# A change to a kernel

A Trainium2 kernel in Tile. Each change is traced through the code before it is run; then its result is given, and at the end why.

## The inputs

From the reference program:

~~~python
D_MODEL = 2048
BATCH = 1
SEQ = 256
DEPTH = 1
CONV_CH = D_MODEL
CONV_K = 3
N_HEADS = 16
N_KV_HEADS = 4
GROUP = N_HEADS // N_KV_HEADS
HEAD_DIM = 128
CMP_LEN = 32
CMP_STRIDE = 16
CMP_HIDDEN = 2 * HEAD_DIM
SLC_LEN = 64
SLC_TOPN = 16
WINDOW = 512
Q_BLOCK = 128
D_FF = 4 * D_MODEL
PLE_DIM = 256
REL_BUCKETS = 32
REL_EXACT = REL_BUCKETS // 2
REL_MAX_DIST = 4096
LN_EPS = 1e-5
NEG_INF = -1e30
FORCE_SCORE = 1e9
DN_ALPHA = (2 * DEPTH) ** 0.25
DN_BETA = (8 * DEPTH) ** -0.25
kernel_name = "hybrid_conv_nsa_gated_block"
_drawn_inputs = setup_inputs
def setup_inputs(seed: int = 0) -> dict:
    key = jax.random.key(seed)
    ks = jax.random.split(key, 24)
    f32 = jnp.float32
    n_in = sum(_in_sizes())
    kv_flat = CMP_LEN * HEAD_DIM
    def nrm(k, shape, scale):
        return jax.random.normal(k, shape, f32) * scale
    return {
        "x": nrm(ks[0], (BATCH, SEQ, D_MODEL), 1.0),
        "p": nrm(ks[1], (DEPTH, BATCH, SEQ, PLE_DIM), 1.0),
        "w_in": nrm(ks[2], (DEPTH, D_MODEL, n_in), D_MODEL ** -0.5),
        "conv_w": nrm(ks[3], (DEPTH, CONV_K, CONV_CH), CONV_K ** -0.5),
        "cmp_pe_k": nrm(ks[4], (DEPTH, CMP_LEN, HEAD_DIM), 0.1),
        "cmp_w1_k": nrm(ks[5], (DEPTH, kv_flat, CMP_HIDDEN), kv_flat ** -0.5),
        "cmp_w2_k": nrm(ks[6], (DEPTH, CMP_HIDDEN, HEAD_DIM), CMP_HIDDEN ** -0.5),
        "cmp_pe_v": nrm(ks[7], (DEPTH, CMP_LEN, HEAD_DIM), 0.1),
        "cmp_w1_v": nrm(ks[8], (DEPTH, kv_flat, CMP_HIDDEN), kv_flat ** -0.5),
        "cmp_w2_v": nrm(ks[9], (DEPTH, CMP_HIDDEN, HEAD_DIM), CMP_HIDDEN ** -0.5),
        "w_conv_out": nrm(ks[10], (DEPTH, CONV_CH, D_MODEL), CONV_CH ** -0.5),
        "w_attn_out": nrm(ks[11], (DEPTH, N_HEADS * HEAD_DIM, D_MODEL), (N_HEADS * HEAD_DIM) ** -0.5),
        "w_mix_out": nrm(ks[12], (DEPTH, D_MODEL, D_MODEL), DN_BETA * D_MODEL ** -0.5),
        "ln1_g": 1.0 + nrm(ks[13], (DEPTH, D_MODEL), 0.02),
        "ln1_b": nrm(ks[14], (DEPTH, D_MODEL), 0.02),
        "w_mlp_up": nrm(ks[15], (DEPTH, D_MODEL, D_FF), D_MODEL ** -0.5),
        "w_mlp_down": nrm(ks[16], (DEPTH, D_FF, D_MODEL), DN_BETA * D_FF ** -0.5),
        "w_ple": nrm(ks[17], (DEPTH, PLE_DIM, D_MODEL), DN_BETA * PLE_DIM ** -0.5),
        "w_ple_gate": nrm(ks[18], (DEPTH, D_MODEL, D_MODEL), D_MODEL ** -0.5),
        "ln2_g": 1.0 + nrm(ks[19], (DEPTH, D_MODEL), 0.02),
        "ln2_b": nrm(ks[20], (DEPTH, D_MODEL), 0.02),
        "rel_bias": nrm(ks[21], (REL_BUCKETS, N_HEADS), 0.5),
    }
def setup_inputs(seed=0):
    import zlib
    import numpy as np
    out = dict(_drawn_inputs(seed))
    spreads = {}
    factors = {'cmp_pe_k': 8.0,
     'cmp_w1_k': 3.63,
     'cmp_w2_k': 3.706,
     'cmp_pe_v': 7.024,
     'ln1_g': 2.72,
     'ln1_b': 2.735,
     'ln2_g': 2.912,
     'ln2_b': 2.87,
     'rel_bias': 2.74}
    for name, (base, spread) in spreads.items():
        noise = np.random.default_rng([zlib.crc32(name.encode()), seed]).standard_normal(out[name].shape)
        drawn = base * np.exp(spread * noise) if base else spread * noise
        out[name] = __import__('jax').numpy.asarray(drawn.astype(out[name].dtype))
    for name, factor in factors.items():
        out[name] = (out[name] * factor).astype(out[name].dtype)
    return out
~~~

## The kernel

This version passes the check below. Parts that the changes do not touch are left out, as marked.

~~~python
from contextlib import ExitStack, nullcontext
import numpy as np
import concourse.bass as bass
import concourse.tile as tile
from concourse import mybir
from concourse._compat import with_exitstack
from concourse.masks import make_identity
F32 = mybir.dt.float32
F32R = mybir.dt.float32r
AF = mybir.ActivationFunctionType
ALU = mybir.AluOpType
AX = mybir.AxisListType
P = 128
T = 256
NT = T // P
D = 2048
KT = D // P
DFF = 4 * D
NH, NKV, HD = 16, 4, 128
CMP_LEN, CMP_STRIDE = 32, 16
NCMP = (T - CMP_LEN) // CMP_STRIDE + 1
HID = 2 * HD
NB = 32
PLE = 256
LN_EPS = 1e-5
NEG = -1e30
ALPHA = 2.0 ** 0.25
SCALE = HD ** -0.5
GELU_C = 0.7978845608028654
LOG_STARTS = (16, 23, 32, 46, 64, 91, 128, 182)
C_BG, C_CG, C_HX, C_Q = 0, D, 2 * D, 3 * D
C_KC, C_VC, C_KS, C_VS, C_KW, C_VW = (4 * D + 512 * i for i in range(6))
C_NG = 4 * D + 512 * 6
C_MA = C_NG + 3 * NH
C_MB = C_MA + D
@with_exitstack
def block_kernel(ctx: ExitStack, tc: tile.TileContext, x, p, w_in, conv_w, cmp_pe_k, cmp_w1_k, cmp_w2_k,
# ... lines 38 to 40 left out
    x, p, w_in, conv_w, w_conv_out, w_attn_out, w_mix_out, w_mlp_up, w_mlp_down, w_ple, w_ple_gate, out = (
        a[0] for a in (x, p, w_in, conv_w, w_conv_out, w_attn_out, w_mix_out, w_mlp_up, w_mlp_down, w_ple,
                       w_ple_gate, out))
    p = p[0]
    const = ctx.enter_context(tc.tile_pool(name="const", bufs=1))
    big = ctx.enter_context(tc.tile_pool(name="big", bufs=1))
    wp = ctx.enter_context(tc.tile_pool(name="wp", bufs=1))
    dram = ctx.enter_context(tc.tile_pool(name="dram", bufs=1, space=bass.MemoryType.DRAM))
    psum = ctx.enter_context(tc.tile_pool(name="psum", bufs=1, space=bass.MemoryType.PSUM))
    def f32(ap):
        return ap.bitcast(F32)
    def after(ins):
        return tc.issue_after(ins) if ins is not None else nullcontext()
    def split(src, hi, lo):
        last_hi[0] = nc.scalar.activation(hi, src, AF.Copy).ins
        last_lo[0] = nc.vector.tensor_sub(lo, src, f32(hi)).ins
        return last_lo[0]
    last_hi, last_lo, last_whi, last_wlo, last_raw = [None], [None], [None], [None], [None]
    def on_rows(src):
        return src.rearrange("(k p) n -> p k n", p=P)
    def wchunk(src, nk, n, behind=None):
        raw = wp.tile([P, nk, n], F32, tag="raw", name="raw", bufs=4)
        last_raw[0] = nc.sync.dma_start(raw, src).ins
        hi = wp.tile([P, nk, n], F32R, tag="whi", name="whi", bufs=4)
        lo = wp.tile([P, nk, n], F32R, tag="wlo", name="wlo", bufs=3)
        low, high = behind if isinstance(behind, tuple) else (behind, None)
        with after(high):
            last_whi[0] = nc.scalar.activation(hi, raw, AF.Copy).ins
        with after(low):
            last_wlo[0] = nc.vector.tensor_sub(lo, raw, f32(hi)).ins
        return hi, lo
    def wstat(src, c0, mov, evac, r0=0, nk=4, ahead=None, behind=None, ps=None):
        apart = ps is not None
        if not apart:
            ps = [mm([P, 2, T]) for _ in range(2)]
        for k0 in range(0, KT, nk):
            hi, lo = wchunk(on_rows(src[r0 + k0 * P:r0 + (k0 + nk) * P, c0:c0 + 256]), nk, 256,
                            behind(k0 // nk) if behind is not None else None)
            if ahead is not None:
                for kk in range(nk):
                    ahead(k0 + kk)
            def high(kk, f):
                last_mm[0] = nc.tensor.matmul(
                    ps[f].rearrange("p a t -> p (a t)"), hi[:, kk, f * P:(f + 1) * P],
                    mov[:, k0 + kk].rearrange("p a t -> p (a t)"), start=(k0 + kk == 0),
                    stop=(k0 + kk == KT - 1), skip_group_check=True).ins
            def low(kk, f):
                last_mm[0] = nc.tensor.matmul(ps[f][:, 1, :], lo[:, kk, f * P:(f + 1) * P],
                                              mov[:, k0 + kk, 0, :], start=False, stop=False,
                                              skip_group_check=True).ins
            last = k0 + nk == KT
            parts_ = (low, high) if last and ahead is None or ahead is None and k0 // nk % 2 == 1 else (high, low)
            if apart:
                order = [(part, kk, f) for part in parts_ for f in range(2) for kk in range(nk)]
                if last:
                    order.sort(key=lambda o: o[2])
            else:
                order = [(part, kk, f) for part in parts_ for kk in range(nk) for f in range(2)]
            for part, kk, f in order:
                part(kk, f)
            yield
        for f in range(2 if evac is not None else 0):
            evac(f, ps[f][:, 0, :], ps[f][:, 1, :])
    def xstat(src, c0, n, sta, evac, r0=0, nkt=KT, ahead=None, behind=None, ps=None, kt0=0):
        if ps is None:
            ps = [mm([P, n]) for _ in range(NT)]
        for k2 in range(nkt // 2):
            hi, lo = wchunk(on_rows(src[r0 + k2 * 256:r0 + (k2 + 1) * 256, c0:c0 + n]), 2, n,
                            behind(k2) if behind is not None else None)
            for kk in range(2):
# ... lines 111 to 113 left out
                for t in range(NT):
                    ts = slice(t * P, (t + 1) * P)
                    nc.tensor.matmul(ps[t], sta[:, kt0 + kt, 0, ts], hi[:, kk, :], start=(kt == 0), stop=False)
                    nc.tensor.matmul(ps[t], sta[:, kt0 + kt, 1, ts], hi[:, kk, :], start=False, stop=False)
                for t in range(NT):
                    ts = slice(t * P, (t + 1) * P)
                    last_mm[0] = nc.tensor.matmul(ps[t], sta[:, kt0 + kt, 0, ts], lo[:, kk, :], start=False,
                                                  stop=(kt == nkt - 1)).ins
            yield
        for t in range(NT):
            evac(t, ps[t])
    last_mm = [None]
    shared = []
    turns_of = {"mm": 0, "sc": 0}
    def psum_tile(shape, kind):
        at = {"mm": (0, 1, 2, 3), "sc": (4, 5), "tp": (6,), "po": (7,)}[kind]
        n = turns_of.get(kind, 0)
        turns_of[kind] = n + 1
        return psum.tile(shape, F32, tag=f"b{at[n % len(at)]}", name=kind)
    def mm(shape):
        if not shared:
            return psum_tile(shape, "mm")
        shared.append(None)
        return bank((len(shared) - 2) % 4)
    def bank(i):
        return psum.tile([P, 512], F32, tag=f"b{(2, 3, 0, 1, 4, 5, 6, 7)[i]}", name="s")
    def run(*gens):
        for g in gens:
            for _ in g:
                pass
    def chain(*gens):
        for g in gens:
            yield from g
    def weave(main, places, side):
        done = 0
        for at, _ in enumerate(main):
            while done < len(places) and places[done] <= at:
                next(side, None)
                done += 1
        run(side)
    def evenly(n_side, n_main):
        return [i * n_main // n_side for i in range(n_side)]
    ident = const.tile([P, P], F32, name="ident")
    make_identity(nc, ident)
    NV = (3 + 2) * KT
    vecT = const.tile([P, NV], F32, name="vecT")
    gate = const.tile([P, NT, 3 * NH], F32, name="gate")
    mhalf = const.tile([P, 1], F32, name="mhalf")
    nc.gpsimd.memset(mhalf, -0.5)
    mhalf1 = const.tile([P, 1], F32, name="mhalf1")
    X = big.tile([P, KT, 2, T], F32R, tag="X", name="xT")
    O1 = big.tile([P, 2, 8 * T], F32, tag="O", name="O1")
    craw = O1[:, 0].rearrange("p (i h t) -> p i h t", i=2, h=NKV)
    turns = ("tp", "sc", "po", "sc")
    def transposed(nat, kt, behind=None):
        if shared:
            tp = bank(5 + kt // 2 % 3).rearrange("p (k t) -> p k t", k=2)
        else:
            tp = psum_tile([P, 2, T], turns[kt // 2 % len(turns)])
        with after(behind):
            for k in range(2):
                for t in range(NT):
                    nc.tensor.transpose(tp[:, k, t * P:(t + 1) * P], nat[:, t, (kt + k) * P:(kt + k + 1) * P],
                                        ident)
        return tp
    def add_to(dst):
        def evac(f, a, b):
            nc.scalar.activation(dst[:, f, :], a, AF.Copy)
            nc.vector.tensor_add(dst[:, f, :], dst[:, f, :], b)
        return evac
    def split_to(pool, put):
        def evac(f, a, b):
            m = pool.tile([P, T], F32, tag="ev", name="ev")
            nc.scalar.activation(m, a, AF.Copy)
            nc.vector.tensor_add(m, m, b)
            split(m, *put(f))
        return evac
    def back(a, first, *dims):
        return bass.AP(tensor=a.tensor, offset=a.offset + first, ap=[list(a.ap[0])] + [list(d) for d in dims])
    att = ctx.enter_context(ExitStack())
    ap = att.enter_context(tc.tile_pool(name="att", bufs=2))
    KN = 4 * P + 16
    AT = {(0, 1): 0, (0, 0): P, (1, 0): 2 * P, (2, 0): 3 * P, (1, 1): 3 * P + 16}
    kT = ap.tile([P, NKV, 2, KN], F32R, name="kT", bufs=1)
    vn = ap.tile([P, 2, NT, 2, 512], F32R, name="vn", bufs=1)
    vst = ap.tile([P, NKV, 2, HD], F32R, name="vst", bufs=1)
    rm = ap.tile([P, 4], F32, name="rm", bufs=1)
    pc = ap.tile([P, NT, 2, 4, 16], F32R, name="pc", bufs=1)
    rd = dram.tile([NH, 384], F32, name="rd")
    with tc.tile_pool(name="front", bufs=1) as fp:
        xnat = big.tile([P, NT, D], F32, tag="B", name="xnat")
        def x_load(kt):
            nc.sync.dma_start(xnat[:, :, kt * P:(kt + 2) * P],
                              x[:, kt * P:(kt + 2) * P].rearrange("(t p) d -> p t d", p=P))
        x_split = []
        def x_turn(kt):
            tp = transposed(xnat, kt, last_mm[0])
            low = split(tp, X[:, kt:kt + 2, 0, :], X[:, kt:kt + 2, 1, :])
            x_split.append((low, last_hi[0]))
        def x_ahead(kt):
            if kt % 2 == 0 and kt + 2 < KT:
                x_load(kt + 2)
                x_turn(kt + 2)
        warm = fp.tile([P, 1], F32, name="warm")
        nc.scalar.activation(warm, mhalf, AF.Copy)
        x_load(0)
        idle = X[:, KT - 1].rearrange("p a t -> p (a t)")
        nc.vector.memset(f32(idle), 0.0)
        for _ in range(3):
            pw = psum_tile([P, 512], "po")
            last_mm[0] = nc.tensor.matmul(pw, idle[:, :P], idle, start=True, stop=True).ins
        x_turn(0)
        run(wstat(w_in, C_KC, X, add_to(craw[:, 0, 0:2]), nk=2, ahead=x_ahead, behind=lambda k: x_split[k]))
        vecs = fp.tile([NV, P], F32, name="vecs")
        nc.gpsimd.dma_start(vecs[:3 * KT, :], conv_w.rearrange("k (c p) -> (k c) p", p=P))
        nc.gpsimd.dma_start(vecs[3 * KT:4 * KT, :], ln1_g.rearrange("o (c p) -> (o c) p", p=P))
        nc.gpsimd.dma_start(vecs[4 * KT:, :], ln1_b.rearrange("o (c p) -> (o c) p", p=P))
        tp = psum_tile([P, NV], "tp")
        with after(last_mm[0]):
            nc.tensor.transpose(tp, vecs, ident[:NV, :NV])
        nc.vector.tensor_copy(vecT, tp)
        tab = fp.tile([NB + 1, NH], F32, name="tab")
        nc.vector.memset(tab, NEG)
        nc.gpsimd.dma_start(tab[:NB, :], rel_bias)
        oh = ap.tile([NB + 1, 384], F32, tag="s1", name="oh")
        nc.gpsimd.dma_start(oh, onehot)
        nc.gpsimd.dma_start(rm, rowmask)
        pr = psum_tile([NH, 384], "sc")
        with after(last_mm[0]):
            nc.tensor.matmul(pr, tab, oh, start=True, stop=True)
        rv = ap.tile([NH, 384], F32, tag="s1", name="rv")
        nc.scalar.activation(rv, pr, AF.Copy)
        nc.gpsimd.dma_start(rd, rv)
        pn = fp.tile([CMP_LEN, 2, HD], F32, name="pn")
        peT = fp.tile([P, 2, CMP_LEN], F32, name="peT")
        tp = psum_tile([P, 2, CMP_LEN], "tp")
        for i, pe in enumerate((cmp_pe_k, cmp_pe_v)):
            nc.gpsimd.dma_start(pn[:, i, :], pe[0])
            with after(last_mm[0]):
                nc.tensor.transpose(tp[:, i, :], pn[:, i, :], ident[:CMP_LEN, :CMP_LEN])
        nc.vector.tensor_copy(peT, tp)
        run(wstat(w_in, C_KC + 256, X, add_to(craw[:, 0, 2:4])))
        nb = NKV * NCMP
        blk = big.tile([P, 2, CMP_LEN, 2, NKV * NCMP], F32R, tag="B", name="blk")
        craw_v = [wstat(w_in, C_VC + 256 * h, X, add_to(craw[:, 1, 2 * h:2 * h + 2])) for h in range(2)]
        def blocks(i):
            r = craw[:, i]
            bk = O1[:, 1, :CMP_LEN * nb].rearrange("p (l h c) -> p l h c", l=CMP_LEN, h=NKV)
            for h in range(NKV):
                view = bass.AP(tensor=r.tensor, offset=r.offset + T * h,
                               ap=[list(r.ap[0]), [1, CMP_LEN], [CMP_STRIDE, NCMP]])
                with after(last_wlo[0]):
                    nc.vector.tensor_tensor(bk[:, :, h, :], view,
                                            peT[:, i, :, None].to_broadcast([P, CMP_LEN, NCMP]), op=ALU.add)
                hs_ = slice(h * NCMP, (h + 1) * NCMP)
                split(bk[:, :, h, :], blk[:, i, :, 0, hs_], blk[:, i, :, 1, hs_])
                yield
        def compress(i, w1, w2):
            w2s = fp.tile([P, 2, HD], F32, tag="w2s", name="w2s")
            nc.gpsimd.dma_start(w2s, w2[0].rearrange("(e p) d -> p e d", p=P))
            ph = psum_tile([2 * nb, HID], "po")
            for l4 in range(CMP_LEN // 4):
                hi, lo = wchunk(on_rows(w1[0][l4 * 512:(l4 + 1) * 512, :]), 4, HID)
                for part in (hi, lo):
                    for k in range(4):
                        l = 4 * l4 + k
                        nc.tensor.matmul(ph, blk[:, i, l].rearrange("p a n -> p (a n)"), part[:, k, :],
                                         start=(part is hi and l == 0), stop=(part is lo and l == CMP_LEN - 1))
                if i == 0 and l4 >= 4:
                    next(blocks_v)
                yield
            hs = fp.tile([2 * nb, HID], F32, tag="hs", name="hs")
            nc.scalar.activation(hs, ph, AF.Copy)
            yield
            tp = psum_tile([P, 2, 2, 64], "tp")
            for e in range(2):
                nc.tensor.transpose(tp[:, e].rearrange("p a n -> p (a n)")[:, :2 * nb],
                                    hs[:, e * P:(e + 1) * P], ident[:2 * nb, :2 * nb])
            both = tp.rearrange("p e a n -> p e (a n)")
            g0 = fp.tile([P, 2, nb], F32, tag="g0", name="g0")
            g1 = fp.tile([P, 2, nb], F32, tag="g1", name="g1")
# ... lines 295 to 302 left out
            if i == 0:
                yield
                pk = psum_tile([P, NKV, NCMP], "po")
                for e in range(2):
                    nc.tensor.matmul(pk.rearrange("p h c -> p (h c)"), w2s[:, e, :], g0[:, e, :],
                                     start=(e == 0), stop=(e == 1))
                c0 = AT[2, 0]
                nc.vector.memset(f32(kT[:, :, :, c0 + NCMP:c0 + 16]), 0.0)
                split(pk, kT[:, :, 0, c0:c0 + NCMP], kT[:, :, 1, c0:c0 + NCMP])
            else:
                hx = fp.tile([P, 2, NKV, 8, 16], F32, name="hx")
# ... lines 314 to 320 left out
                yield
                pv = psum_tile([P, NKV, HD], "po")
                for h in range(NKV):
                    for e in range(2):
                        nc.tensor.matmul(pv[:, h, :], hx[:, e, h].rearrange("p g c -> p (g c)"),
                                         w2s[:, e, :], start=(e == 0), stop=(e == 1))
                vh, vl = vst[:, :, 0, :], vst[:, :, 1, :]
                split(pv, vh, vl)
                low0 = fp.tile([P, NKV, HD], F32, name="low0")
                nc.vector.tensor_scalar(low0, f32(vl), rm[:, 1:2], None, op0=ALU.mult)
                nc.vector.tensor_scalar(vl, f32(vl), rm[:, 3:4], None, op0=ALU.mult)
                for v, c, low in ((vl, 2, f32(vl)), (vh, 0, low0)):
                    nc.vector.scalar_tensor_tensor(v, f32(vh), rm[:, c:c + 1], low, op0=ALU.mult, op1=ALU.add)
            yield
        def v_window(lo_cols):
            def evac(t, ps):
                if lo_cols:
                    split(ps, vn[:, 1, t, 0, :280], vn[:, 1, t, 1, :280])
                else:
                    split(ps[:, :232], vn[:, 1, t, 0, 280:], vn[:, 1, t, 1, 280:])
                    nc.scalar.activation(gate[:, t, :], ps[:, 232:], AF.Sigmoid)
            return evac
        def keys(i, h):
            def evac(f, a, b):
                m = ap.tile([P, T], F32, tag="ev", name="ev")
                nc.scalar.activation(m, a, AF.Copy)
                nc.vector.tensor_add(m, m, b)
                k = kT[:, 2 * h + f]
                first, step = AT[i, 0], AT[i, 1] - AT[i, 0]
                split(m.rearrange("p (k t) -> p k t", k=2),
                      *(back(k, n * KN + first, (step, 2), (1, P)) for n in range(2)))
            return evac
        proj = [wstat(w_in, c0 + 256 * h, X, keys(i, h)) for i, c0 in enumerate((C_KS, C_KW)) for h in range(2)]
        proj += [xstat(w_in, C_VS, 512, X, lambda t, ps: split(ps, vn[:, 0, t, 0, :], vn[:, 0, t, 1, :])),
                 xstat(w_in, C_VW, 280, X, v_window(True)), xstat(w_in, C_VW + 280, 280, X, v_window(False))]
        blocks_v = blocks(1)
        weave(chain(*craw_v), (2, 3, 4, 5), blocks(0))
        weave(chain(*proj), evenly(8, 12) + [12, 13] + [12 + k for k in evenly(8, 12)] + [25, 27],
              chain(compress(0, cmp_w1_k, cmp_w2_k), compress(1, cmp_w1_v, cmp_w2_v)))
    o = big.tile([P, NH, T], F32, tag="O", name="o")
    aT = big.tile([P, KT, 2, T], F32R, tag="B", name="aT")
    def q_block(j, q):
        def put(h):
            return split_to(ap, lambda f: (q[:, 2 * h + f, 0, :], q[:, 2 * h + f, 1, :]))
        return [wstat(w_in, C_Q + j * 512 + 256 * h, X, put(h)) for h in range(2)]
    def conv_block(cp, c):
        cg = cp.tile([P, 2, T], F32, tag="cg", name="cg")
        z = cp.tile([P, 2, T + 2], F32, tag="z", name="z")
        cv = cp.tile([P, 2, T], F32, tag="cv", name="cv")
        def ev_hx(f, a, b):
            nc.vector.memset(z[:, f, 0:2], 0.0)
            nc.scalar.activation(z[:, f, 2:], a, AF.Copy)
            nc.vector.tensor_add(z[:, f, 2:], z[:, f, 2:], b)
            nc.vector.tensor_mul(z[:, f, 2:], z[:, f, 2:], cg[:, f, :])
            w = c + f
            nc.vector.tensor_scalar(cv[:, f, :], z[:, f, 0:T], vecT[:, w:w + 1], None, op0=ALU.mult)
            for k in (1, 2):
                nc.vector.scalar_tensor_tensor(cv[:, f, :], z[:, f, k:k + T], vecT[:, k * KT + w:k * KT + w + 1],
                                               cv[:, f, :], op0=ALU.mult, op1=ALU.add)
        def ev_bg(f, a, b):
            nc.scalar.activation(cg[:, f, :], a, AF.Copy)
            nc.vector.tensor_add(cg[:, f, :], cg[:, f, :], b)
            nc.vector.tensor_mul(cv[:, f, :], cv[:, f, :], cg[:, f, :])
            split(cv[:, f, :], aT[:, c + f, 0, :], aT[:, c + f, 1, :])
# ... lines 385 to 387 left out
    def attend(j, q):
        bias = ap.tile([P, 4, T], F32, tag="bias", name="bias", bufs=1)
        nc.scalar.dma_start(bias, bass.AP(tensor=rd.tensor, offset=rd.offset + 4 * j * 384,
                                          ap=[[1, P], [384, 4], [1, T]]))
        cb = ap.tile([P, NT, 4, 16], F32, tag="cb", name="cb", bufs=1)
# ... lines 393 to 396 left out
        cs = [ap.tile([P, NT, 2, 16], F32, tag="cs", name="cs") for _ in range(2)]
        def scores(g):
            hh = 4 * j + g
            s_all[g] = []
            for t in range(NT):
                s = ap.tile([P, 2, t + 1, P], F32, tag=f"s{t}", name="s")
                m = ap.tile([P, 6], F32, name="m", bufs=4)
# ... lines 404 to 437 left out
        def compressed(pair):
            s, h0 = cs[pair], 12 * j + 6 * pair
            st = ap.tile([P, 2, NT, 2], F32, tag="cst", name="cst", bufs=1)
# ... lines 441 to 453 left out
        def compressed_turn():
            tp = psum_tile([P, NT, P], "tp")
            for t in range(NT):
                nc.tensor.transpose(tp[:, t, :], f32(pc[:, t]).rearrange("p g n c -> p (g n c)"), ident)
            pcT = ap.tile([P, NT, P], F32R, tag="pcT", name="pcT", bufs=1)
            nc.scalar.activation(pcT, tp, AF.Copy)
            return pcT
        def turn(s, t, pT, g):
            tp = psum_tile([P, 2, t + 1, P], "tp")
            for b in range(2):
                for k in range(t + 1):
                    nc.tensor.transpose(tp[:, b, k, :], s[:, b, 1 - k if t and b == 0 else k], ident)
            split(tp, pT[:, 0, :, t:2 * t + 1, g, :], pT[:, 1, :, t:2 * t + 1, g, :])
        def values(pair, pT, pcT):
            po = psum_tile([P, NT, 2, P], "po")
# ... lines 469 to 486 left out
        for g in range(4):
# ... lines 488 to 490 left out
            if g % 2 == 0:
                pT = ap.tile([P, 2, 2, 3, 2, P], F32R, tag="pT", name="pT", bufs=1)
# ... lines 493 to 501 left out
    with tc.tile_pool(name="conv", bufs=1) as cp:
        q = ap.tile([P, 4, 2, T], F32R, tag="q", name="q", bufs=1)
        run(*q_block(0, q))
        for j in range(4):
            dense = conv_block(cp, 4 * j) + conv_block(cp, 4 * j + 2)
            if j < 3:
                nxt = ap.tile([P, 4, 2, T], F32R, tag="q", name="q", bufs=1)
# ... lines 509 to 513 left out
    post = ctx.enter_context(tc.tile_pool(name="post", bufs=2))
    post.tile([P, 320], F32, tag="gap", name="gap", bufs=1)
    late = ctx.enter_context(tc.tile_pool(name="late", bufs=1))
    ya = post.tile([P, NT, D], F32, tag="Y", name="ya", bufs=1)
    def sums_to(m, dst):
        sa = post.tile([P, 4, P], F32, tag="pn", name="sa", bufs=1)
        step = m.ap[1][0]
        nc.vector.tensor_sub(sa[:, 0:2, :], back(m, P, (-P, 2), (1, P)), back(m, step + P, (-step, 2), (1, P)))
        nc.vector.tensor_sub(sa[:, 2, :], sa[:, 0, :], m[:, 0, :P])
        nc.vector.tensor_add(sa[:, 3, :], sa[:, 2, :], m[:, 1, :P])
        split(sa, dst[:, :, 0, :], dst[:, :, 1, :])
    class Seven:
        def __init__(self, rows, c0, mat, raw, t, forms, b, t0, n=8, p0=0):
            self.rows, self.c0, self.mat, self.raw, self.t, self.forms, self.b, self.t0, self.n, self.p0 = (
                rows, c0, mat, raw, t, forms, b, t0, n, p0)
            self.raws, self.ts, self.sums, self.acc, self.onto, self.first = {}, {}, {}, {}, {}, p0
        def load(self, p):
            self.raws[p] = self.raw(p)
            with after(last_raw[0]):
                nc.sync.dma_start(self.raws[p], self.rows[:, p, :, self.c0:self.c0 + 1024])
        def b_forms(self, p):
            b = self.forms[:, self.b(p):self.b(p) + 4]
            split(back(self.raws[p], 0, (1536, 2), (1, 512)), b[:, 0:2], b[:, 2:4])
        def t_sums(self, p):
            r = self.raws[p]
            t13, t24 = (self.ts.setdefault(p, self.t(p)))[:2]
            nc.vector.tensor_tensor(t13, back(r, 0, (1536, 2), (1, 512)),
                                    r[:, 0, None, 512:].to_broadcast([P, 2, 512]), op=ALU.add)
            nc.vector.tensor_add(t24[:, 0], t13[:, 1], r[:, 0, :512])
            nc.vector.tensor_add(t24[:, 1], t24[:, 0], r[:, 1, :512])
        def t_forms(self, p):
            i, t = self.t0, self.ts[p]
            if len(t) == 3:
                split(t[2], self.forms[:, i:i + 4], self.forms[:, i + 4:i + 8])
            else:
                for i, t in zip((i, i + 2), t):
                    split(t, self.forms[:, i:i + 2], self.forms[:, i + 4:i + 6])
# ... lines 551 to 567 left out
        def second(self, own):
            for q in range(self.p0, self.n, 2):
                ps = self.onto.get(2) or (self.acc[1] if own is None else own)
                nk = min(2, self.n - q)
                hi, lo = wchunk(self.rows[:, q:q + nk, 1, self.c0:self.c0 + 512], nk, 512)
                for k in range(nk):
                    for i, (a, w) in enumerate(((0, hi), (1, hi), (0, lo))):
                        last_mm[0] = nc.tensor.matmul(ps, self.mat[:, 2 * (q + k) + 1, a, 0:P], w[:, k, :],
                                                      start=(own is not None and q + k == 0 and i == 0),
                                                      stop=(q + k == self.n - 1 and i == 2),
                                                      skip_group_check=own is None).ins
                yield
    def in_pairs(w):
        return w.rearrange("(q k p) n -> p q k n", k=2, p=P)
    def gate_seven(c_gate, raw):
        return Seven(in_pairs(w_in), c_gate + 1024, X, raw,
                     lambda p: [post.tile([P, 2, 512], F32, tag="m2", name="t") for _ in range(2)], None,
                     lambda p: 0, 4)
    def side(sv, tag):
        def x_sums(p):
            m = post.tile([P, 2, T], F32, tag=tag, name="m", bufs=1 if tag == "pT" else 2)
            nc.vector.tensor_add(m, f32(sv.mat[:, 2 * p:2 * p + 2, 0, :]), f32(sv.mat[:, 2 * p:2 * p + 2, 1, :]))
            sv.sums[p] = sv.forms[:, 12 + p % 2 * 2:14 + p % 2 * 2].rearrange("p a (c b t) -> p (a c) b t", c=2, b=2)
            sums_to(m, sv.sums[p])
# ... lines 592 to 611 left out
    def branch(c_gate, w, sta, sv, g, put, after_seven, last_two, close_at, meanwhile=lambda: iter(())):
        sg = {}
        def gate_block(j):
            sg[j] = post.tile([P, NT, 512], F32, tag="sg", name="sg")
            return xstat(w_in, c_gate + j * 512, 512, X,
                         lambda t, ps: nc.scalar.activation(sg[j][:, t, :], ps, AF.Sigmoid), ps=[bank(0), bank(1)])
        def out_block(j, banks, ahead=None):
            return xstat(w, j * 512, 512, sta, lambda t, ps: put(j, t, ps, sg[j][:, t, :]), ps=banks, ahead=ahead)
        sevens = side(sv, "pT")
# ... lines 621 to 626 left out
        u = [post.tile([P, 2, 512], F32, tag="m2", name="u") for _ in range(2)]
# ... lines 628 to 651 left out
    def put_a(j, t, ps, sg):
        nc.vector.tensor_mul(ya[:, t, j * 512:(j + 1) * 512], ps, sg)
    seven_a = gate_seven(C_MA, lambda p: late.tile([P, 2, 1024], F32, tag="rs", name="rs", bufs=1))
    seven_a.forms = post.tile([P, 16, 512], F32R, tag="C", name="forms", bufs=1)
# ... lines 656 to 658 left out
    def o_split():
        oT.append(post.tile([P, KT, 2, T], F32R, tag="C", name="oT", bufs=1))
    def o_turn(j, sg):
        def ahead(kt):
            k = kt // 4 if j == 2 else kt // 2
            if (kt % 4 == 0 if j == 2 else kt % 2 == 0) and k < 4:
                c = 2 * k + 8 * (j - 2)
                with after(last_whi[0]), after(last_wlo[0]):
                    split(o[:, c:c + 2, :], oT[0][:, c:c + 2, 0, :], oT[0][:, c:c + 2, 1, :])
        return ahead
    seven_b = gate_seven(C_MB, lambda p: tr[-1][:, p % 2])
    tr = []
    def next_load():
        tr.append(big.tile([P, 2, 2, 1024], F32, tag="O", name="tr"))
        seven_b.load(0)
        yield
    branch(C_MA, w_conv_out, aT, seven_a, ya[:, :, 1024:], put_a, o_split, o_turn, (0, 2, 3, 5, 6), next_load)
    seven_b.forms = big.tile([P, 16, 512], F32R, tag="B", name="forms")
    g_mix = late.tile([P, NT, 1024], F32, tag="rs", name="g", bufs=1)
    mixes = []
    def put_mix(j, t, ps, sg):
        nc.vector.tensor_mul(sg, ps, sg)
        nc.vector.tensor_add(sg, sg, ya[:, t, j * 512:(j + 1) * 512])
    def mix_tile():
        mixes.append(big.tile([P, KT, 2, T], F32R, tag="B", name="mix"))
    def mix_turn(todo):
        def ahead(kt):
            if kt in todo:
                j, nat, k = todo[kt]
                k0 = 4 * j + k
                tp = transposed(nat, k)
                split(tp, mixes[0][:, k0:k0 + 2, 0, :], mixes[0][:, k0:k0 + 2, 1, :])
        return ahead
    def mix_turns(j, sg):
        if j == 2:
            return mix_turn({6: (0, sg[0], 0), 8: (0, sg[0], 2), 10: (1, sg[1], 0), 12: (1, sg[1], 2)})
        return mix_turn({4: (2, sg[2], 0), 8: (2, sg[2], 2)})
    sg = branch(C_MB, w_attn_out, oT[0], seven_b, g_mix, put_mix, mix_tile, mix_turns, (0, 2, 3, 5, 6))
    mix = mixes[0]
    xres = post.tile([P, NT, D], F32, tag="C", name="xres", bufs=1)
    pn = post.tile([P, NT, PLE], F32, name="pn", bufs=1)
    nc.scalar.dma_start(pn, p.rearrange("(t p) d -> p t d", p=P))
    pT = post.tile([P, 2, 2, T], F32R, name="pT", bufs=1)
    tp = transposed(pn, 0)
    split(tp, pT[:, :, 0, :], pT[:, :, 1, :])
    y = post.tile([P, NT, D], F32, tag="Y", name="y", bufs=1)
    stats = post.tile([P, NT, 4, 6], F32, tag="st", name="stats", bufs=1)
    def moments(t, stats):
        mv = post.tile([P, 2], F32, tag="mv", name="mv")
        nc.vector.bn_aggr(mv, stats[:, t].rearrange("p a b -> p (a b)"))
        r = post.tile([P, 1], F32, tag="r", name="r")
        nc.vector.tensor_scalar(r, mv[:, 1:2], LN_EPS, None, op0=ALU.add)
        r2 = post.tile([P, 1], F32, tag="r2", name="r2")
        nc.gpsimd.tensor_tensor(r2, r, mhalf, op=ALU.pow)
        return mv[:, 0:1], r2
    sv_mix = Seven(in_pairs(w_mix_out), 0, mix, lambda p: tr[-1][:, p % 2],
                   lambda p: [post.tile([P, 2, 512], F32, tag="m2", name="t") for _ in range(2)],
                   big.tile([P, 16, 512], F32R, tag="X", name="forms"), lambda p: 0, 4, n=4)
    def mix_block(j, banks, k0=0, ahead=None):
        cs = slice(j * 512, (j + 1) * 512)
        def ev(t, ps):
            if k0:
                nc.vector.tensor_add(y[:, t, cs], y[:, t, cs], ps)
            else:
                nc.vector.scalar_tensor_tensor(y[:, t, cs], xres[:, t, cs], ALPHA, ps, op0=ALU.mult, op1=ALU.add)
            nc.vector.bn_stats(stats[:, t, j, :], y[:, t, cs])
        return xstat(w_mix_out, j * 512, 512, mix, ev, r0=k0 * P, nkt=KT - k0, ps=banks, ahead=ahead, kt0=k0)
    def x_again():
        for i in range(17):
            if i in (1, 5, 9, 13):
                cs = slice((2, 3, 0, 1)[i // 4] * 512, (2, 3, 0, 1)[i // 4] * 512 + 512)
                with after(last_raw[0]):
                    nc.sync.dma_start(xres[:, :, cs], x[:, cs].rearrange("(t p) d -> p t d", p=P))
            yield
    def mix_close():
        a = sv_mix.acc
        u = [post.tile([P, 2, 512], F32, tag="m2", name="u") for _ in range(2)]
# ... lines 736 to 740 left out
        for dst, v, w, op in ((y00, x00, a[1], ALU.add), (u2, u2, a[6], ALU.add), (u4, u2, a[5], ALU.subtract),
                              (y11, x11, a[5], ALU.add), (y01, x01, a[3], ALU.add), (u3, u2, a[7], ALU.add),
                              (y10, x10, a[4], ALU.add), (y01, y01, u4, ALU.subtract), (y10, y10, u3, ALU.add),
                              (y11, y11, u3, ALU.subtract)):
# ... lines 745 to 750 left out
        ps = bank(4)
        for i, _ in enumerate(sv_mix.second(ps)):
# ... lines 753 to 761 left out
    C = post.tile([P, 2, NT * D], F32, tag="C", name="ple_gb", bufs=1)
    ple = C[:, 0].rearrange("p (t d) -> p t d", t=NT)
    gb = C[:, 1].rearrange("p (t d) -> p t d", t=2)
    x1 = big.tile([P, KT, 2, T], F32R, tag="X", name="x1")
    mv1 = post.tile([P, NT, 2], F32, name="mv1", bufs=1)
    r1 = post.tile([P, 2, NT], F32, name="r1", bufs=1)
# ... lines 768 to 772 left out
    def x1_norm(j):
        cs = slice(j * 512, (j + 1) * 512)
        for t in range(NT):
            last = nc.vector.tensor_scalar(y[:, t, cs], y[:, t, cs], mom[t][0], mom[t][1],
                                           op0=ALU.subtract, op1=ALU.mult)
        return last.ins
    x1_lo = []
    def x1_turn(kt0):
        tp = transposed(y, kt0, last_mm[0])
        m = post.tile([P, 2, T], F32, tag="m2", name="m", bufs=2)
        for k in range(2):
            kt = kt0 + k
            g, b = vecT[:, 3 * KT + kt:3 * KT + kt + 1], vecT[:, 4 * KT + kt:4 * KT + kt + 1]
            with after(last_hi[0]):
                nc.scalar.activation(m[:, k, :], tp[:, k, :], AF.Identity, bias=b, scale=g)
        x1_lo.append(split(m, x1[:, kt0:kt0 + 2, 0, :], x1[:, kt0:kt0 + 2, 1, :]))
    def residual(i, j):
        cs = slice(j * 512, (j + 1) * 512)
        for t in range(NT):
            v = y[:, t, cs]
            with after(last_wlo[0]):
                if i == 2:
                    nc.vector.scalar_tensor_tensor(v, v, ALPHA, ple[:, t, cs], op0=ALU.mult, op1=ALU.add)
                else:
                    nc.vector.tensor_tensor(v, v, gb[:, i, cs], op=(ALU.mult, ALU.add)[i])
    def gb_load(dst, i, v):
        with after(last_wlo[0]):
            nc.vector.memset(dst[:, i, 0:1], 0.0)
        nc.gpsimd.dma_start(dst[:, i, :], v.to_broadcast([P, D]))
    def steps_of(*calls):
        for f, *args in calls:
            f(*args)
            yield
# ... lines 806 to 816 left out
    def x1_ahead(kt):
        if kt % 4 == 0 and kt + 8 < KT:
            with tc.issue_after(x1_lo[kt // 2]):
                x1_norm(kt // 4 + 2)
        if kt % 2 == 0 and kt + 6 < KT:
            x1_turn(kt + 6)
    for j in range(4):
        cs = slice(j * 512, (j + 1) * 512)
        def ev_gate(t, ps):
            sg = post.tile([P, 512], F32, tag="sg", name="sg")
            nc.scalar.activation(sg, ps, AF.Sigmoid)
            nc.vector.tensor_mul(ple[:, t, cs], sg, ple[:, t, cs])
# ... lines 829 to 837 left out
    stats2 = post.tile([P, NT, 4, 6], F32, tag="st", name="stats2", bufs=1)
    def finish(t, turned=()):
        mu, rs = moments(t, stats2)
        if turned:
            tp = bank(4)
            nc.tensor.transpose(tp[0:1, 0:P], mu, ident)
            row = post.tile([1, P], F32, name="row", bufs=1)
# ... lines 845 to 859 left out
    def up(c, p, banks):
        ps = [b.rearrange("p (a t) -> p a t", a=2) for b in banks]
        yield from wstat(w_mlp_up, c * 2048 + p * 256, x1, None, ps=ps)
        ab = post.tile([P, 2, 2, T], F32, tag="m2", name="ab", bufs=2)
# ... lines 864 to 870 left out
        if p < sv.n:
            if p == 5 and c < 3:
                sv.sums[p] = post.tile([P, 4, 2, P], F32R, tag="pT", name="sums", bufs=1)
            else:
                sv.sums[p] = post.tile([P, 4, 2, P], F32R, tag="sg", name="sums")
            sums_to(m, sv.sums[p])
    def down(c, j, banks, nkt=KT):
        cs = slice(j * 512, (j + 1) * 512)
        def ev(t, ps):
            nc.vector.tensor_add(y[:, t, cs], y[:, t, cs], ps)
            if c == 3:
                nc.vector.bn_stats(stats2[:, t, j, :], y[:, t, cs])
        k0 = sv.n * 2 % KT if j < 2 else 0
        return xstat(w_mlp_down, j * 512, 512, h, ev if nkt == KT else lambda t, ps: None, r0=c * 2048 + k0 * P,
                     nkt=nkt - k0, ps=banks, kt0=k0), ev
    def up_banks(c, p):
        a, b = (0, 1) if p > 1 else ((0, 1), (6, 7))[p] if c == 0 else ((0, 3), (1, 2))[p]
        return [bank(a), bank(b)]
    for c in range(4):
        h = big.tile([P, KT, 2, T], F32R, tag="B", name="h")
        forms = post.tile([P, 16, 512], F32R, tag="C", name="forms", bufs=1)
        tr = big.tile([P, 8, 512], F32, tag="O", name="tr")
        tf = tr[:, 0:4]
        def raw(p):
            if p % 2 == 0:
                return late.tile([P, 2, 1024], F32, tag="rs", name="rs", bufs=1)
            return tr[:, 4:8].rearrange("p (k a) n -> p k (a n)", k=2)
# ... lines 898 to 901 left out
        def quarters(c0):
            return [y[:, t, a:a + 512] for t in range(2) for a in (c0, c0 + 512)]
        def close(a, u, y00, y01, y10, y11):
            u2, u3, u4 = u
            nc.scalar.activation(u2, a[1], AF.Copy)
            for out_, v, w, op in ((y00, y00, a[1], ALU.add), (y01, y01, a[3], ALU.add),
                                   (u2, u2, a[6], ALU.add), (u4, u2, a[5], ALU.subtract),
                                   (u3, u2, a[7], ALU.add), (y11, y11, a[5], ALU.add),
                                   (y10, y10, a[4], ALU.add), (y01, y01, u4, ALU.subtract),
                                   (y10, y10, u3, ALU.add), (y11, y11, u3, ALU.subtract)):
                with after(last_wlo[0]):
                    nc.vector.tensor_tensor(out_, v, w, op=op)
# ... lines 914 to 933 left out
        for i in range(5):
# ... lines 935 to 945 left out
            if i == 3:
                u = [post.tile([P, 2, 512], F32, tag="m2", name="u", bufs=2) for _ in range(2)]
# ... lines 948 to 952 left out
        ps = bank(4)
# ... lines 954 to 980 left out
    wh = big.tile([P, KT, 512], F32R, tag="X", name="wh")
    wl = []
    def last_weights():
        raws = []
        def load(k):
            rows = on_rows(w_mlp_down[(3 * KT + k) * P:(3 * KT + k + (4 if k == 0 else 2)) * P, 3 * 512:])
            if k == 0:
                two = late.tile([P, 4, 512], F32, tag="rs", name="rawl", bufs=1)
                raws.extend((two[:, 0:2], two[:, 2:4]))
                raw = two
            else:
                raws.append(post.tile([P, 2, 512], F32, tag="pT", name="rawl", bufs=1) if k == 4 else
                            post.tile([P, 2, 512], F32, tag="sg", name="rawl") if k in (6, 8) else
                            wp.tile([P, 2, 512], F32, tag="raw", name="rawl", bufs=4))
                raw = raws[-1]
            last_raw[0] = nc.sync.dma_start(raw, rows).ins
# ... lines 997 to 1009 left out
    for i in range(8):
        if i == 3:
            sv.products(7, (1, 3, 5, 7, 6, 4))
            wl.append(post.tile([P, KT, 512], F32R, tag="C", name="wl", bufs=1))
# ... lines 1014 to 1016 left out
        if i == 2:
            gb2 = big.tile([P, 2, D], F32, tag="O", name="gb2")
            gb_load(gb2, 0, ln2_g)
            gb_load(gb2, 1, ln2_b)
        if i == 3:
            u = [post.tile([P, 2, 512], F32, tag="m2", name="u", bufs=2) for _ in range(2)]
# ... lines 1023 to 1026 left out
    def block_stats(j, t):
        with after(last_wlo[0]):
            nc.vector.bn_stats(stats2[:, t, j, :], y[:, t, j * 512:(j + 1) * 512])
    ps = bank(4)
# ... lines 1031 to 1041 left out
    yg = post.tile([P, 2, 512], F32, tag="m2", name="yg")
    for t in range(NT):
        ts = slice(t * P, (t + 1) * P)
        ps = bank(6 + t)
        for kt in range(KT):
# ... lines 1047 to 1062 left out
def _onehot():
    e = np.zeros((NB + 1, 384), np.float32)
    for i in range(383):
        d = i - 127
        if d < 0:
            e[NB, i] = 1.0
        elif d < 16:
            e[d, i] = 1.0
        else:
            e[15 + sum(d >= s for s in LOG_STARTS), i] = 1.0
    e[NB, 383] = 1.0
    return e
def _rowmask():
    e = np.zeros((2, 4, 16, 4), np.float32)
    for g in range(2):
        e[g, 0, :, 2 * g] = e[g, 2, :, 2 * g] = e[g, 1, :, 2 * g + 1] = 1.0
    return e.reshape(P, 4)
_INS = ['x', 'p', 'w_in', 'conv_w', 'cmp_pe_k', 'cmp_w1_k', 'cmp_w2_k', 'cmp_pe_v', 'cmp_w1_v', 'cmp_w2_v',
        'w_conv_out', 'w_attn_out', 'w_mix_out', 'ln1_g', 'ln1_b', 'w_mlp_up', 'w_mlp_down', 'w_ple',
        'w_ple_gate', 'ln2_g', 'ln2_b', 'rel_bias']
_OUTS = [((1, 256, 2048), 'float32')]
def kernel(**inputs):
# ... lines 1085 to 1093 left out
    for name, a in given.items():
        arrays[f"in_{name}_dram"] = a
        args.append(nc.dram_tensor(f"in_{name}_dram", a.shape, _mybir.dt.from_np(a.dtype), kind="ExternalInput").ap())
    for i, (shape, dtype) in enumerate(_OUTS):
        dt = _mybir.dt.from_np(np.dtype(dtype))
        args.append(nc.dram_tensor(f"out_{i}_dram", shape, dt, kind="ExternalOutput").ap())
# ... lines 1100 to 1105 left out
~~~

## The check

Each version is built for the chip and then run in the instruction-level simulator with its race detector on. The run must end, and the outputs must be finite and agree with the reference within bounds. A version can fail by a data race, a semaphore race, a deadlock, NaN or inf, wrong values, a read of memory that it has not written, or a refusal by the build. The simulator fills memory that was never written with NaN and refuses most reads of bytes that still belong to an earlier tile. Tile gives a tile its slot at its first write; tiles of one tag take their slots in the order in which the code first writes them, while other ready work may be reordered; a deadlock over slots is found when the kernel is built. The race detector takes semaphore waits and drains, with what follows from them, as order. Queue order serves between TensorE's matmuls and transposes, except in the row-tile case below; on another engine it does not order a compute instruction's write after an earlier compute instruction's read, whatever the distance. It also counts as data races, when nothing orders them, two engines on one PSUM bank and 32-partition quadrant, reads included; two matmuls from different row tiles of one tiling mode into one bank and quadrant; and two Pool instructions in which different Q7 cores both read or both write the same 16 partitions, the cores being counted from each operand's start partition. A wait on an engine's compute instruction covers its earlier compute instructions. Most reads of SBUF or PSUM bytes last written under another tensor's name are refused, padding included.

## Change 1, to the kernel above

~~~diff
--- before.py
+++ after.py
@@ -203,41 +203,99 @@
     with tc.tile_pool(name="front", bufs=1) as fp:
         xnat = big.tile([P, NT, D], F32, tag="B", name="xnat")
         def x_load(kt):
-            nc.sync.dma_start(xnat[:, :, kt * P:(kt + 2) * P],
-                              x[:, kt * P:(kt + 2) * P].rearrange("(t p) d -> p t d", p=P))
+            with after(last_raw[0]):
+                last_raw[0] = nc.sync.dma_start(xnat[:, :, kt * P:(kt + 2) * P],
+                                                x[:, kt * P:(kt + 2) * P].rearrange("(t p) d -> p t d", p=P)).ins
         x_split = []
-        def x_turn(kt):
+        def x_turn(kt, apart):
             tp = transposed(xnat, kt, last_mm[0])
-            low = split(tp, X[:, kt:kt + 2, 0, :], X[:, kt:kt + 2, 1, :])
-            x_split.append((low, last_hi[0]))
-        def x_ahead(kt):
-            if kt % 2 == 0 and kt + 2 < KT:
-                x_load(kt + 2)
-                x_turn(kt + 2)
+            if apart:
+                for k in range(2):
+                    with after(last_lo[0]):
+                        low = split(tp[:, k], X[:, kt + k, 0, :], X[:, kt + k, 1, :])
+                    x_split.append((low, last_hi[0]))
+            else:
+                low = split(tp, X[:, kt:kt + 2, 0, :], X[:, kt:kt + 2, 1, :])
+                x_split.extend([(low, last_hi[0])] * 2)
         warm = fp.tile([P, 1], F32, name="warm")
         nc.scalar.activation(warm, mhalf, AF.Copy)
         x_load(0)
         idle = X[:, KT - 1].rearrange("p a t -> p (a t)")
         nc.vector.memset(f32(idle), 0.0)
-        for _ in range(3):
-            pw = psum_tile([P, 512], "po")
-            last_mm[0] = nc.tensor.matmul(pw, idle[:, :P], idle, start=True, stop=True).ins
-        x_turn(0)
-        run(wstat(w_in, C_KC, X, add_to(craw[:, 0, 0:2]), nk=2, ahead=x_ahead, behind=lambda k: x_split[k]))
+        def idles(n, cols):
+            for _ in range(n):
+                pw = psum_tile([P, 512], "po")
+                with after(last_mm[0]):
+                    last_mm[0] = nc.tensor.matmul(pw[:, :cols], idle[:, :P], idle[:, :cols], start=True, stop=True).ins
+        def on_sync(dst, src):
+            with after(last_raw[0]):
+                last_raw[0] = nc.sync.dma_start(dst, src).ins
+        def piece(k0, nk):
+            raw = wp.tile([P, nk, 512], F32, tag="raw", name="raw", bufs=4)
+            on_sync(raw, on_rows(w_in[k0 * P:(k0 + nk) * P, C_KC:C_KC + 512]))
+            return raw
+        sizes = [1] * 6 + [2] * 5
+        starts = [sum(sizes[:i]) for i in range(len(sizes))]
+        raws = {i: piece(starts[i], 1) for i in range(2)}
+        x_load(2)
+        raws.update({i: piece(starts[i], 1) for i in (2, 3)})
+        x_load(4)
+        idles(3, 512)
+        x_turn(0, True)
+        idles(2, 256)
+        ps = [mm([P, 2, T]) for _ in range(4)]
+        for i, (k0, nk) in enumerate(zip(starts, sizes)):
+            if k0 >= 4 and k0 % 2 == 0 and k0 + 2 < KT:
+                x_load(k0 + 2)
+            raw = raws.pop(i, None)
+            if raw is None:
+                raw = piece(k0, nk)
+            hi = wp.tile([P, nk, 512], F32R, tag="whi", name="whi", bufs=4)
+            lo = wp.tile([P, nk, 512], F32R, tag="wlo", name="wlo", bufs=3)
+            low, high = x_split[k0]
+            with after(high):
+                last_whi[0] = nc.scalar.activation(hi, raw, AF.Copy).ins
+            with after(low):
+                last_wlo[0] = nc.vector.tensor_sub(lo, raw, f32(hi)).ins
+            steps = [(part, kk, f) for part in (0, 1) for kk in range(nk) for f in range(4)]
+            if k0 + nk == KT:
+                steps.sort(key=lambda o: o[2])
+            for n, (part, kk, f) in enumerate(steps):
+                if n == 4 * nk and nk == 2 and k0 + 2 < KT:
+                    x_turn(k0 + 2, False)
+                w, mov = (lo, X[:, k0 + kk, 0]) if part else (hi, X[:, k0 + kk].rearrange("p a t -> p (a t)"))
+                with after(last_mm[0]):
+                    last_mm[0] = nc.tensor.matmul(
+                        ps[f][:, 1, :] if part else ps[f].rearrange("p a t -> p (a t)"), w[:, kk, f * P:(f + 1) * P],
+                        mov, start=(k0 + kk == 0 and not part), stop=(k0 + kk == KT - 1 and part == 1),
+                        skip_group_check=True).ins
+            if nk == 1 and k0 % 2 == 0:
+                x_turn(k0 + 2, k0 == 0)
+            if i == 3:
+                held = last_wlo[0]
+        keep = add_to(craw[:, 0])
+        for f in range(4):
+            keep(f, ps[f][:, 0, :], ps[f][:, 1, :])
+        last_pool = [None]
+        def on_pool(dst, src):
+            with after(last_pool[0]):
+                last_pool[0] = nc.gpsimd.dma_start(dst, src).ins
         vecs = fp.tile([NV, P], F32, name="vecs")
-        nc.gpsimd.dma_start(vecs[:3 * KT, :], conv_w.rearrange("k (c p) -> (k c) p", p=P))
-        nc.gpsimd.dma_start(vecs[3 * KT:4 * KT, :], ln1_g.rearrange("o (c p) -> (o c) p", p=P))
-        nc.gpsimd.dma_start(vecs[4 * KT:, :], ln1_b.rearrange("o (c p) -> (o c) p", p=P))
+        with after(held):
+            nc.vector.memset(vecs[:, 0:1], 0.0)
+        on_pool(vecs[:3 * KT, :], conv_w.rearrange("k (c p) -> (k c) p", p=P))
+        on_pool(vecs[3 * KT:4 * KT, :], ln1_g.rearrange("o (c p) -> (o c) p", p=P))
+        on_pool(vecs[4 * KT:, :], ln1_b.rearrange("o (c p) -> (o c) p", p=P))
         tp = psum_tile([P, NV], "tp")
         with after(last_mm[0]):
             nc.tensor.transpose(tp, vecs, ident[:NV, :NV])
         nc.vector.tensor_copy(vecT, tp)
         tab = fp.tile([NB + 1, NH], F32, name="tab")
         nc.vector.memset(tab, NEG)
-        nc.gpsimd.dma_start(tab[:NB, :], rel_bias)
+        on_pool(tab[:NB, :], rel_bias)
         oh = ap.tile([NB + 1, 384], F32, tag="s1", name="oh")
-        nc.gpsimd.dma_start(oh, onehot)
-        nc.gpsimd.dma_start(rm, rowmask)
+        on_pool(oh, onehot)
+        on_pool(rm, rowmask)
         pr = psum_tile([NH, 384], "sc")
         with after(last_mm[0]):
             nc.tensor.matmul(pr, tab, oh, start=True, stop=True)
@@ -248,11 +306,10 @@
         peT = fp.tile([P, 2, CMP_LEN], F32, name="peT")
         tp = psum_tile([P, 2, CMP_LEN], "tp")
         for i, pe in enumerate((cmp_pe_k, cmp_pe_v)):
-            nc.gpsimd.dma_start(pn[:, i, :], pe[0])
+            on_pool(pn[:, i, :], pe[0])
             with after(last_mm[0]):
                 nc.tensor.transpose(tp[:, i, :], pn[:, i, :], ident[:CMP_LEN, :CMP_LEN])
         nc.vector.tensor_copy(peT, tp)
-        run(wstat(w_in, C_KC + 256, X, add_to(craw[:, 0, 2:4])))
         nb = NKV * NCMP
         blk = big.tile([P, 2, CMP_LEN, 2, NKV * NCMP], F32R, tag="B", name="blk")
         craw_v = [wstat(w_in, C_VC + 256 * h, X, add_to(craw[:, 1, 2 * h:2 * h + 2])) for h in range(2)]
@@ -270,7 +327,7 @@
                 yield
         def compress(i, w1, w2):
             w2s = fp.tile([P, 2, HD], F32, tag="w2s", name="w2s")
-            nc.gpsimd.dma_start(w2s, w2[0].rearrange("(e p) d -> p e d", p=P))
+            on_pool(w2s, w2[0].rearrange("(e p) d -> p e d", p=P))
             ph = psum_tile([2 * nb, HID], "po")
             for l4 in range(CMP_LEN // 4):
                 hi, lo = wchunk(on_rows(w1[0][l4 * 512:(l4 + 1) * 512, :]), 4, HID)
~~~

### Trace

1. Hunks in order.
- `x_load`: the x DMAs join the `last_raw` chain on the sync queue; touches `xnat` (tag B).
- `x_turn(kt, apart)`: splits per k or in pairs and appends two `x_split` entries per call; touches X and banks b4–b6, b7.
- `idles`, `on_sync`, `piece`: warm-up matmuls on b7; 512-column weight pieces under tag raw (4 slots).
- Main loop: replaces both `wstat` runs on C_KC; four `mm` tiles b0–b3; tags whi (4) and wlo (3); evacuation to `craw[:, 0]`.
- `on_pool`: gpsimd DMAs chained through `last_pool`; new memset `vecs[:, 0:1]` after `held`.
- Second `wstat(C_KC + 256)` removed; `w2s` goes through `on_pool`.

2. Indices. `starts` = 0,1,2,3,4,5,6,8,10,12,14, which covers 16 k-tiles. Loads: 0, 2, 4 up front; then k0=4→6, 6→8, 8→10, 10→12, 12→14. At k0=14, `k0 + 2 < KT` is false. Turns: 0 up front; after k0=0→2 (apart), k0=2→4, k0=4→6; at n=8 of k0=6→8, 8→10, 10→12, 12→14. Each load is traced before its turn: load 6 at the top of k0=4, turn 6 at its end; load 14 and turn 14 both in k0=12.

3. Is `x_split[k0]` present when read? Length is 2 after turn 0 (k0=0, 1), 4 after k0=0 (k0=2, 3), 6 after k0=2 (k0=4, 5), 8 after k0=4 (index 6), 10 during k0=6 (index 8), and 16 during k0=12 (index 14). No index runs short. The matmuls at k0=6 read `X[:, 6]` and `X[:, 7]`, both written by turn 6; k0=14 reads 14 and 15, written by turn 14.

4. Shapes and space. `[P, 2, 512]` fp32 is 4 KiB per partition, the same as `[P, 4, 256]` in `wchunk`, so the tag sizes do not grow. `ps[f]` is `[P, 2, T]`, 512 fp32, one bank. In apart mode `tp[:, k]` is `[P, 256]` against `X[:, kt + k, 0, :]`, `[P, 256]`. `pw[:, :256]` takes `idle[:, :256]` as the moving operand, the same dtype as the stationary one. `craw[:, 0]` is `[P, 4, T]` and f runs 0..3 over `w[:, kk, f*128:(f+1)*128]`, so head f gets columns C_KC + 128f, as the two old runs gave.

5. Accumulation flags. At k0=0 the steps are part 0, f=0..3, with `start=True` over the whole bank; the low parts follow with `start=False` onto columns 256..511, whose bits are set. The Trainium skill, "PSUM — Partial Sum Buffer", says a matmul without the first flag adds where the bit is set, so half 0 holds hi·xhi and half 1 holds hi·xlo + lo·xhi, which `add_to` sums. At k0=14 the stable sort by f gives, per bank, (0,0), (0,1), (1,0), (1,1). `stop` falls on (1,1), the last matmul into that bank. That last matmul covers only half of the bank; the same page states the last flag has no observable effect, and `skip_group_check=True` is set on every one of these matmuls. The next `wstat` has `turns_of["mm"]` = 4, so it takes b0 and b1 after their evacuation, as it did after two old runs.

6. Slot cycle on raw? Sync order: x0, r0, r1, x2, r2, r3, x4, then x6, r4, r5, x8, r6, x10, r7, and so on. r0–r3 fill the four slots. r4 needs r0 released by hi0 and lo0, which wait only on turn 0's first split and so on x0. r5 needs lo1, which follows turn 0's second split. r6 needs lo2, which follows turn 2, needing x2 and the k0=0 matmuls. r10 needs lo6, which follows turn 6, needing x6, issued much earlier. Every x load a release depends on precedes the blocked piece in the queue.

7. Slot cycle on whi or wlo? lo3 needs lo0's slot, freed by the k0=0 low matmuls. lo6 (i=6) needs lo3's slot; hi4 needs hi0's. All of these matmuls lie earlier in the `last_mm` chain and need only earlier splits and weight pieces. Inside k0=6, turn 8's transposes go after the eight high matmuls and need x8 only; x8 sits behind r5, cleared in step 6. The low matmuls chain on `last_mm`, which transposes do not update, so no edge points back.

8. PSUM tags for turns. `turns[kt // 2 % 4]`: 0→b6, 2→b4, 4→b7, 6→b5, 8→b6, 10→b4, 12→b7, 14→b5. On b7 the five `pw` tiles come first, each touched by one matmul and chained, then turn 4. Each turn's tile is released by its split, which needs only its transposes. In apart mode, the ScalarE read of `tp[:, 0]` could meet the k=1 transposes in the same bank, and ScalarE on `tp[:, 1]` could meet VectorE on `tp[:, 0]`. Both accesses go to one Tile tile, and Tile serialises same-bank pairs of two engines within a tile. The `after(last_lo[0])` edge binds the VectorE subtract only: lo k=1 after lo k=0, in trace order.

9. Is `idle` overwritten early? `idle` is `X[:, 15]`, zeroed by the memset before any `idles` call. `idles(2, 256)` reads it after turn 0, which writes only X[0] and X[1]. Turn 14 writes X[15] after these reads; it is a tracked write-after-read on tile X across engines, so a semaphore is emitted.

10. The new memset. `vecs[:, 0:1]` is VectorE on 80 partitions from partition 0, fp32, SBUF, which is a legal operand. The three DMAs overwrite column 0 on partitions 0–47, 48–63 and 64–79. Each overlaps the memset in the same tile, so a write-after-write wait is emitted; `gb_load` relies on the same overlap. All 80 rows are fully rewritten before the transpose reads them, so no zero survives. `held` is set at i=3, before use, and is a VectorE instruction like the memset.

11. Pool chain. Order: vecs ×3, tab, oh, rm, pn ×2, w2s(0), w2s(1). `oh` precedes `rv` under tag s1 with two slots. The unchained `rd` DMA waits on `rv`, which needs tab and oh. If it is placed among the chained DMAs, what it needs comes from earlier entries and from TensorE work that needs no later pool DMA. w2s(1) needs w2s(0)'s single slot, freed by the `pk` matmuls in `compress(0)`, and it is last in the chain. The `cb` lines in `attend` are left out and are not guessed at. The first three DMAs wait for lo3, which depends on nothing in this chain; `ident` and `mhalf` come earlier on gpsimd.

12. Removed block. The second `wstat` carried no explicit waits. `craw[:, 0, 2:4]` is now written by `keep(2)` and `keep(3)` under O1 before `blocks(0)` reads it. `blk` takes tag B after `xnat`'s last reader, turn 14's transposes.

13. Weighing. No index, slot cycle, unwritten read or flag error follows from the printed lines. The riskiest new access is the apart split, two engines and TensorE on one bank, closed by both halves being slices of the single tile returned by `transposed`. Next is r4–r6 waiting for raw slots ahead of later x loads, closed by `x_load(0)` and `x_load(2)` being issued before them. The forecast is a pass; a deadlock from the denser issue-order edges is the remaining risk.

Verdict before the run: it passes the check (chance of passing: 82 in 100).

### Result

The version passed the check. It also gave the right result on a Trainium2 chip.

## Why change 1 passed

A near version produced NaN or inf:

~~~text
NonfiniteError: sc_209 has 65536 nan elements, 100%
~~~

From that version to this one:

~~~diff
--- before.py
+++ after.py
@@ -246,9 +246,9 @@
         ps = [mm([P, 2, T]) for _ in range(4)]
         for i, (k0, nk) in enumerate(zip(starts, sizes)):
+            if k0 >= 4 and k0 % 2 == 0 and k0 + 2 < KT:
+                x_load(k0 + 2)
             raw = raws.pop(i, None)
             if raw is None:
                 raw = piece(k0, nk)
-            if k0 >= 4 and (k0 + nk) % 2 == 0 and k0 + nk < KT:
-                x_load(k0 + nk)
             hi = wp.tile([P, nk, 512], F32R, tag="whi", name="whi", bufs=4)
             lo = wp.tile([P, nk, 512], F32R, tag="wlo", name="wlo", bufs=3)
~~~

The most fragile place is the pairing of each `x_load` with its `x_turn`. The rule comes from the code's trace order: a transpose of `xnat` sees only loads traced before it. While `nk == 1`, the turn runs a pair ahead: `if nk == 1 and k0 % 2 == 0: x_turn(k0 + 2, k0 == 0)` traces turn 6 at the end of k0=4. The line `if k0 >= 4 and k0 % 2 == 0 and k0 + 2 < KT: x_load(k0 + 2)` traces load 6 at the top of that trip.

The near version tested `(k0 + nk) % 2 == 0`. At k0=4 that sum is 5, so nothing loads, and `x_load(6)` comes at k0=5, after turn 6. Loads 8 to 14 fall in the same trips in both versions. Turn 6 therefore read columns 768 to 1023 of `xnat`, never written, which the simulator fills with NaN.

The message fits. `turns[6 // 2 % 4]` is `"sc"`, and `[P, 2, T]` holds 128 × 2 × 256 = 65536 elements, all NaN. So `sc_209` is likely turn 6's tile; turns 2, 10 and 14 are also `"sc"` but have their loads. The near version on a chip: not run.

The trace in hindsight. The forecast was right. Step 2 decided it: "load 6 at the top of k0=4, turn 6 at its end". Step 13 did not rank that pairing among the risks.

These "only" claims are false, without effect. Step 6, "wait only on turn 0's first split": hi0 and lo0 also read r0, so they wait for its DMA. Step 7, "need x8 only": turn 8 also needs b6 released by turn 0's splits. Step 8, "needs only its transposes": turn 14's split writes `X[:, 15]`, so it also waits for the `idles` matmuls that read it, as step 9 itself notes.

Steps 8, 9 and 10 rested on Tile's dependency tracking, not on printed waits. The run found no race there, and the build found no deadlock, which settles step 13's open doubt.

To carry over. When a loop with uneven trip sizes prefetches slices of one tile, list for every slice the trip that traces its load and the trip that traces its first read, above all where the trip size changes.
